# A change to a kernel

A Trainium2 kernel in raw Bass. Each change is traced through the code before it is run; then its result is given, and at the end why.

## The inputs

From the reference program:

~~~python
D_MODEL = 1024
BATCH = 1
SEQ = 256
DEPTH = 2
HEAD_DIM = 64
HGRN_WIDTH = D_MODEL // 4
HGRN_HEADS = HGRN_WIDTH // HEAD_DIM
HGRN_KEY_DIM = HEAD_DIM
HGRN_VAL_DIM = HEAD_DIM
HGRN_KEY_WIDTH = HGRN_HEADS * HGRN_KEY_DIM
HGRN_CHUNK = 64
ATTN_WIDTH = 3 * D_MODEL // 8
ATTN_HEADS = ATTN_WIDTH // HEAD_DIM
DILATED_PAIRS = ((128, 1), (512, 4), (2048, 16))
ATTN_BLOCK = 128
NUM_BUCKETS = 32
MAX_DISTANCE = 2048
SSM_WIDTH = D_MODEL - HGRN_WIDTH - ATTN_WIDTH
SSM_HEADS = SSM_WIDTH // HEAD_DIM
SSM_GROUPS = 2
SSM_STATE = 128
SSM_CONV = 4
SSM_CHUNK = 64
SSM_CONV_CH = SSM_WIDTH + 2 * SSM_GROUPS * SSM_STATE
MIX_WIDTH = HGRN_WIDTH + ATTN_WIDTH + SSM_WIDTH
IN_SIZES = (HGRN_KEY_WIDTH, HGRN_KEY_WIDTH, HGRN_WIDTH, HGRN_WIDTH, ATTN_WIDTH, ATTN_WIDTH, ATTN_WIDTH, SSM_WIDTH, SSM_CONV_CH, SSM_HEADS)
IN_COLS = 2 * HGRN_KEY_WIDTH + 2 * HGRN_WIDTH + 3 * ATTN_WIDTH + SSM_WIDTH + SSM_CONV_CH + SSM_HEADS
PEER_HEADS = 8
PEER_NKEYS = 128
PEER_DKEY = 128
def setup_inputs(seed=0):
    out = dict(first_inputs(seed))
    for name, value in second_inputs(seed + 1).items():
        if name != "x":
            out[name + "_2"] = value
    return out
def setup_inputs(seed=0):
    import zlib
    import numpy as np
    out = dict(_drawn_inputs(seed))
    spreads = {}
    factors = {'hgrn_norm_w': 5.056,
     'q_norm_w': 8.0,
     'k_norm_w': 8.0,
     'rel_bias': 2.783,
     'ssm_d': 4.402,
     'ffn_norm_w': 8.0,
     'ret_gn_2': 8.0,
     'sg_ln_2': 8.0,
     'norm_xa_2': 8.0,
     'norm_mem_2': 8.0,
     'norm_ffn_2': 3.745,
     'final_norm_2': 2.852}
    for name, (base, spread) in spreads.items():
        noise = np.random.default_rng([zlib.crc32(name.encode()), seed]).standard_normal(out[name].shape)
        drawn = base * np.exp(spread * noise) if base else spread * noise
        out[name] = jnp.asarray(drawn.astype(out[name].dtype))
    for name, factor in factors.items():
        out[name] = (out[name] * factor).astype(out[name].dtype)
    return out
~~~

## The kernel

This version passes the check below. Parts that the changes do not touch are left out, as marked.

~~~python
from collections import defaultdict
from contextlib import ExitStack, contextmanager
import numpy as np
import concourse.bass as bass
from concourse import mybir
ALU = mybir.AluOpType
ACT = mybir.ActivationFunctionType
AX = mybir.AxisListType
F32 = mybir.dt.float32
F32R = mybir.dt.float32r
U32 = mybir.dt.uint32
P = 128
T = 256
D = 1024
TT = T // P
KD = D // P
# ... lines 17 to 21 left out
HG_HEADS, AT_HEADS, SS_HEADS = 4, 6, 6
# ... lines 23 to 41 left out
STAGES = 4
GATES = T * NKEYS // 2
HELD = BLOCKS // 2
# ... lines 45 to 52 left out
OUT_SLOTS = 3
HELD_SLOTS = 4
BACK = {15 + 2 * k: k for k in range(8)}
IN2 = 3 * 256 + 2 * 256 + 2 * 512 + 512 + 3 * D
RET_HEADS, RET_V = 4, 128
D_FF = 2816
KF = D_FF // P
HYBRID_BLOCKS = [
    ("w_in", 0, KD, 0, 512), ("w_in", 0, KD, 512, 256), ("w_in", 0, KD, 768, 512), ("w_in", 0, KD, 1280, 512),
    ("w_in", 0, KD, 2560, 512), ("w_in", 0, KD, 3072, 390), ("w_in", 0, KD, 1792, 512), ("w_in", 0, KD, 2304, 256),
# ... lines 63 to 68 stand in the diff
        return [((l, "k", pair, n), "xa_k_2", l, 4 * n, 4, 256 * pair, 256) for n in range(2)]
    def values(l, half):
        return [((l, "v", half, n), "xa_v_2", l, 2 * n, 2, 512 * half, 512) for n in range(4)]
    chunks = []
    for l in range(DEPTH):
        def columns4(tag, src, c0):
            chunks.extend(((l, *tag, n), src, l, 4 * n, 4, c0, 256) for n in range(2))
        def rows2(tag, src, n, c0):
            chunks.append(((l, *tag), src, l, 2 * n, 2, c0, 512))
# ... lines 78 to 84 left out
        for half in range(2):
# ... lines 86 to 89 left out
        for half, n in ((0, 0), (0, 1), (1, 0), (1, 1), (0, 2), (0, 3), (1, 2), (1, 3)):
# ... lines 91 to 95 left out
        for half in range(2):
# ... lines 97 to 103 left out
        for half in range(2):
# ... lines 105 to 112 left out
CHUNKS = second_chunks()
AT = {c[0]: g for g, c in enumerate(CHUNKS)}
COLUMNS = {"w_in": IN1, "w_out": D, "peer_w_query": D, "w_in_2": IN2, "w_a_out_2": D, "w_b_out_2": D, "w_c_out_2": D,
# ... lines 116 to 133 left out
class Steps:
    def __init__(self, before=None):
        self.known = before
        self.marks, self.per, self.turns, self.semaphores = {}, {}, {}, {}
class Program:
# ... lines 139 to 141 left out
    def count(self, name=None, stream=None):
        counted = stream or self.own_name
        self.counts[counted] += 1
        if name:
            name = self.named(name)
            assert name not in self.steps.marks, name
            self.steps.marks[name] = (counted, [(loop, base[counted]) for loop, _, base in self.path],
                                      self.counts[counted])
        return self.steps.semaphores[counted], 16 if stream else 1
    def mark(self, name):
        self.steps.marks[self.named(name)] = (self.own_name, [(loop, base[self.own_name]) for loop, _, base in self.path],
                                              self.counts[self.own_name])
# ... lines 154 to 164 left out
        self.steps.turns[name] = turns
# ... lines 166 to 176 left out
        semaphore = self.steps.semaphores[counted]
        if known is None:
            return semaphore, 1
        mine = {name: i for name, i, _ in self.path}
# ... lines 181 to 197 left out
    def at(self, name, back=0):
        if self.steps.known is None:
            return self.steps.semaphores["dma_start"], 1
        marks = self.steps.known.marks
        if self.named(name) in marks:
            return self.value(*marks[self.named(name)], back)
        last = [f"{name}@hybrid{DEPTH - 1}"]
        return self.value(*marks[next(k for k in (name, *last) if k in marks)], back)
    def mine(self, lag=0):
        loops = [(loop, base[self.own_name]) for loop, _, base in self.path]
        return self.value(self.own_name, loops, self.counts[self.own_name] - lag)
# ... lines 209 to 233 left out
        at = 2 * (T + P) + REL + n * P
# ... lines 235 to 238 left out
        at = h * (T + P)
# ... lines 240 to 242 left out
    at = 4 * (T + P)
# ... lines 244 to 248 left out
    return {"common": common, "hybrid_const": hybrid, "second_const": second}
def build(nc, dram, out, steps):
    ctx = ExitStack()
    with ctx:
# ... lines 253 to 259 stand in the diff
            pass
        HT_LO = sb("h_t_lo", [P, KD, T], F32R)
        with nc.sbuf_tensor("ring_lo", [P, RAW_SLOTS, CHUNK_SIZE], F32R) as RAW_LO:
            pass
        RING = sb("ring", [P, 2, 4096])
        RAW = RING[:, :, :].rearrange("p a (b n) -> p (a b) n", n=CHUNK_SIZE)
        COMMON = sb("common_sb", [P, N_COMMON])
        with nc.sbuf_tensor("hot_second0", [P, GROUP, 2, P], F32R) as HOT2_EVEN:
            pass
        with nc.sbuf_tensor("h_t_expert", [P, KD, T], F32R) as HT_EXPERT:
            pass
        PHASE = sb("phase_sb", [P, max(N_PHASE_CONST, KD * T)])
# ... lines 272 to 274 left out
        with nc.sbuf_tensor("one_hot", [P, 3072], F32) as ONE:
            pass
        with nc.sbuf_tensor("hot_first", [P, 2, GROUP, P], F32R) as HOT1, \
                nc.sbuf_tensor("hot_mask", [P, GROUP, P], F32) as MASK:
            pass
        with nc.sbuf_tensor("out_hi", [P, OUT_SLOTS, D], F32R) as OUT_HI:
# ... lines 281 to 287 left out
        with nc.sbuf_tensor("out_lo", [P, OUT_SLOTS, D], F32R) as OUT_LO:
# ... lines 289 to 291 left out
        with nc.sbuf_tensor("arena", [P, 32768], F32) as ARENA:
            pass
        with ExitStack() as second:
# ... lines 295 to 300 left out
            W_HI = over("w_hi", [P, HI_SLOTS, CHUNK_SIZE])
# ... lines 302 to 305 left out
        with nc.sbuf_tensor("held_lo", [P, HELD, 512], F32R) as HELD_LO:
            pass
        DOWN_HI, DOWN_LO = sb("down_hi", [P, 2, 2 * D], F32R), sb("down_lo", [P, 2, 2 * D], F32R)
        UP_HI, UP_LO = sb("up_hi", [P, 2, 2 * D], F32R), sb("up_lo", [P, 2, 2 * D], F32R)
        with nc.sbuf_tensor("hk_t", [P, 2, T], F32) as HK, nc.sbuf_tensor("gate_parts", [P, T, 2], F32R) as PARTS, \
                nc.sbuf_tensor("late_b", [P, 2, GROUP * 64], F32) as LATE_B:
            pass
        with nc.sbuf_tensor("held_hi", [P, HELD_SLOTS, 512], F32R) as HELD_HI:
            pass
        HT_HI = sb("h_t_hi", [P, KD, T], F32R)
        PS = ctx.enter_context(nc.psum_tensor("ps", [P, 8, 512], F32))
# ... lines 317 to 331 left out
        SCR = split(SCR_, "p (t d) -> p t d", t=TT)
# ... lines 333 to 345 left out
        (MIX, BIAS, DT, DC, CD, HANK, QKT, SUM, RISE, GRAM, CROSS, RESET), _ = carve(
            mix_at, TT * D, AT_HEADS * (T + P), 6 * T, T, TT * 64, AT_HEADS * T, 6 * T, 2 * T, 2 * T, 4 * T, 2 * T, 2 * T)
# ... lines 348 to 360 left out
        SC = split(SC, "p (t c n) -> p t c n", t=TT, c=HC)
# ... lines 362 to 371 left out
        (SPAR, _, MT, MK, MV, _, Z3, YA, QKVG, ZG, GT, MER, QKR, QKT2, DM, MEMW), _ = carve(
            after_scr, N_SPAR, KD * T, KD * T, KD * T, TT * D, HI_SLOTS * CHUNK_SIZE, N_Z3, 2 * T, TT * 1536,
            TT * 512, TT * 3 * D, TT * D, TT * 512, 4 * T, 4 * (T + P), DEPTH * KD)
# ... lines 375 to 383 left out
        QKVG, ZG, GT, QKR, R, VN, YC = (split(a, "p (t n) -> p t n", t=TT) for a in (QKVG, ZG, GT, QKR, R, VN, YC))
# ... lines 385 to 392 left out
        def hpar(name, a=0, b=None):
            o, n = HYBRID_PARAMS[name]
            return HPAR[:, o + a:o + (n if b is None else b)]
# ... lines 396 to 398 left out
        def weight_block(sp, blocks, tag, l, j):
            name, k0, k, c0, w = blocks[j]
            if j >= 2:
                sp.e.wait_ge(*sp.at(f"{tag}{j - 2}_mm"))
            for half in range(2):
                kk = k // 2
                first = half * kk
                view = ring(j, k, w)[:, first:first + kk, :]
                cols = COLUMNS[name]
# ... lines 408 to 413 stand in the diff
                ap = bass.AP(tensor=dram["peer_down"].tensor, offset=l * (NKEYS * NKEYS * D) + b * (2 * P * D),
                             ap=[[D, P], [P * D, 2], [1, D]])
                view = RING[:, slot, 0:n].rearrange("p (j n) -> p j n", j=2)
            else:
                ap = bass.AP(tensor=dram["peer_up"].tensor, offset=l * (NKEYS * NKEYS * D) + b * (2 * D),
                             ap=[[NKEYS * D, P], [1, n]])
                view = RING[:, slot, n:2 * n]
            sp.e.dma_start(view, ap).then_inc(*sp.count(name, f"dma_{which}{slot}"))
# ... lines 422 to 446 left out
        def norm_scalar(a, tag, src, ready):
            for name in ready:
                a.e.wait_ge(*a.at(name))
            for t in range(TT):
                a.e.activation(SCR[:, t, :], src[:, t, :], ACT.Square, accum_out=STAT[:, 48 + t:49 + t]) \
                    .then_inc(*a.count(f"{tag}_sq{t}"))
            a.e.wait_ge(*a.at(f"{tag}_ms"))
            a.e.activation(STAT[:, 52:54], STAT[:, 50:52], ACT.Sqrt).then_inc(*a.count(f"{tag}_sd"))
        def norm_vector(v, tag, src):
            v.e.wait_ge(*v.at(f"{tag}_sq1"))
            v.e.tensor_scalar(STAT[:, 50:52], STAT[:, 48:50], 1.0 / D, EPS, ALU.mult, ALU.add) \
                .then_inc(*v.count(f"{tag}_ms"))
            v.e.wait_ge(*v.at(f"{tag}_sd"))
            v.e.reciprocal(STAT[:, 54:56], STAT[:, 52:54]).then_inc(*v.count())
            v.e.wait_ge(*v.mine())
            for t in range(TT):
                v.e.tensor_scalar(SCR[:, t, :], src[:, t, :], STAT[:, 54 + t:55 + t], None, ALU.mult) \
                    .then_inc(*v.count(f"{tag}_xn{t}"))
        def spin(pe, n, bank):
            for _ in range(n):
                pe.e.matmul(PS[:, bank, 0:T], IDENT, COMMON[:, 0:T], start=True, stop=True)
        def turn_tensor(pe, tag, src, nk, ready, free=(), turns=0):
            for name in free:
                pe.e.wait_ge(*pe.at(name))
            spin(pe, turns, 7)
            for t in range(TT):
                pe.e.wait_ge(*pe.at(ready[t]))
                for k0 in range(0, nk, 4):
                    kn = min(4, nk - k0)
                    for k in range(k0, k0 + kn):
                        m = pe.e.transpose(PS[:, 4 + 2 * t + k0 // 4, (k - k0) * P:(k - k0 + 1) * P],
                                           src[:, t, k * P:(k + 1) * P], IDENT)
                    m.then_inc(*pe.count(f"{tag}_t{t}{k0 // 4}"))
        def turn_vector(v, tag, dst, nk, weight):
            for t in range(TT):
                for k0 in range(0, nk, 4):
                    kn = min(4, nk - k0)
                    v.e.wait_ge(*v.at(f"{tag}_t{t}{k0 // 4}"))
                    src = PS[:, 4 + 2 * t + k0 // 4, 0:kn * P].rearrange("p (k n) -> p k n", k=kn)
                    to = dst[:, k0:k0 + kn, t * P:(t + 1) * P]
                    name = f"{tag}_done" if t == TT - 1 and k0 + 4 >= nk else None
                    if weight is None:
                        v.e.tensor_copy(to, src).then_inc(*v.count(name))
                    else:
                        w = weight[:, k0:k0 + kn].unsqueeze(2).broadcast_to([P, kn, P])
                        v.e.tensor_tensor(to, src, w, ALU.mult).then_inc(*v.count(name))
        def product(pe, tag, blocks, j, kind, src, bank, free=(), first=True, last=True):
            _, _, k, _, w = blocks[j]
            pe.e.wait_ge(*pe.at(f"{tag}{j}_in"))
            for name in free:
                pe.e.wait_ge(*pe.at(name))
            W = ring(j, k, w)
            if kind == "tokens":
                for t in range(TT):
                    for c0 in range(0, w, 512):
                        cw = min(512, w - c0)
                        b = bank + (t if w <= 512 else 2 * t + c0 // 512)
                        for kc in range(k):
                            m = pe.e.matmul(PS[:, b, 0:cw], src[:, kc, t * P:(t + 1) * P], W[:, kc, c0:c0 + cw],
                                            start=first and kc == 0, stop=last and kc == k - 1)
            else:
                for c in range(-(-w // P)):
                    cw = min(P, w - c * P)
                    for kc in range(k):
                        m = pe.e.matmul(PS[0:cw, bank + c // 2, (c % 2) * T:(c % 2 + 1) * T],
                                        W[:, kc, c * P:c * P + cw], src[:, kc, :], start=kc == 0, stop=kc == k - 1)
            m.then_inc(*pe.count(f"{tag}{j}_mm"))
        def block_pieces(block):
            _, _, _, c0, w = block
            n = TT * w // 256 if c0 < 2560 else -(-w // P)
            return [(i, i == n - 1) for i in range(n)]
        def product_piece(pe, blocks, j, kind, n):
            _, _, k, _, w = blocks[j]
# ... lines 520 to 549 left out
        def hybrid_scalar(a, l):
# ... lines 551 to 558 left out
            for t in range(TT):
                a.e.activation(HV[:, t, :], PS[:, 2 + t, 0:HG_W], ACT.Copy).then_inc(*a.count("h1_ev" if t else None))
# ... lines 561 to 570 left out
            def tokens_out(j):
                _, _, _, c0, w = HYBRID_BLOCKS[j]
                a.e.wait_ge(*a.at(f"h{j}_mm"))
                for t in range(TT):
                    a.e.activation(U[:, t, c0 - 768:c0 - 768 + w], PS[:, 2 * (j % 2) + t, 0:w], ACT.Copy) \
                        .then_inc(*a.count(f"h{j}_ev" if t else None))
            def channels_out(j):
                a.e.wait_ge(*a.at(f"h{j}_mm"))
# ... lines 579 to 595 left out
            for s in (0, 64):
                a.e.activation(grams[s:s + 32, :, :, s + 32:s + 64],
                               PS[s:s + 32, 6:8, :].rearrange("p i (n t) -> p i n t", t=P)[:, :, :, s + 32:s + 64],
                               ACT.Copy).then_inc(*a.count("merge32" if s else None))
# ... lines 600 to 611 left out
            a.e.activation(DT[0:SS_HEADS, 0, :], PS[0:SS_HEADS, 3, T:2 * T], ACT.Copy).then_inc(*a.count("h5_ev"))
# ... lines 613 to 616 left out
            a.e.activation(STAT[0:SS_HEADS, 56:57], hpar("a_log")[0:SS_HEADS], ACT.Exp).then_inc(*a.count("dt_log"))
# ... lines 618 to 624 left out
            for n in range(5):
                a.e.wait_ge(*a.at(f"pt{n}"))
                w = min(4, 18 - 4 * n) * P
                a.e.activation(PT.rearrange("p h k t -> p (h k t)")[:, n * 512:n * 512 + w], PS[:, 4 + n % 4, 0:w],
                               ACT.Copy).then_inc(*a.count(f"pt{n}_ev"))
            tokens_out(6)
            a.e.wait_ge(*a.at("conv"))
            for c in range(CONV_TILES):
                a.e.activation(XC[:, c, :], XC[:, c, :], ACT.Silu, bias=hpar("conv_b", c, c + 1)) \
                    .then_inc(*a.count(f"xc{c}"))
            tokens_out(7)
            a.e.wait_ge(*a.mine())
# ... lines 637 to 645 stand in the diff
                    h = 4 * (j - 10) + 2 * b
                    a.e.activation(PQ[:, h:h + 2, :].rearrange("p h t -> p (h t)"), PS[:, 2 * (j % 2) + b, :],
                                   ACT.Copy).then_inc(*a.count(f"h{j}_ev" if b else None))
            for t in range(TT):
                a.e.wait_ge(*a.at(f"key_mm{t}"))
                for b in range(4):
                    to = SC[:, t, :, :].rearrange("p (h c) n -> p h c n", c=2)[:, 4 * (b % 2):4 * (b % 2) + 4, b // 2, :]
                    a.e.activation(to, PS[:, 4 * t + b, :].rearrange("p (h n) -> p h n", h=4), ACT.Copy) \
# ... lines 654 to 671 left out
            def gates_high(s):
                if s // 2 >= STAGES and s % 2 == 0:
                    a.e.wait_ge(*a.at(f"late_out{s // 2 - STAGES}"))
                a.e.wait_ge(*a.at(f"sum{s}"))
                a.e.activation(early_gates(s), gate_sums(s, 0, 0), ACT.Copy).then_inc(*a.count())
                a.e.activation(late_of(s), gate_sums(s, 0, 1), ACT.Copy).then_inc(*a.count(f"high{s}"))
# ... lines 678 to 694 left out
            def high(which, slot, name):
                to = DOWN_HI if which == "down" else UP_HI
                a.e.activation(to[:, slot, :], raw(which, slot), ACT.Copy).then_inc(*a.count(name))
            def up_high(b, j):
# ... lines 699 to 703 left out
                a.e.activation(OUT_HI[:, out_slot(b, j), :], up_raw(b, j), ACT.Copy).then_inc(*a.count(f"up_hi{b}{j}"))
            for b in range(HELD):
# ... lines 706 to 708 left out
                if b + 1 in SPLIT:
# ... lines 710 to 713 left out
                    a.e.activation(held_slot(b + 1), act_of(b + 1), ACT.Copy).then_inc(*a.count(f"held_hi{b + 1}"))
                    up_high(b + 1, 1)
                if b == HELD - 10:
                    a.e.activation(HT_EXPERT[:, :, :], HT[:, :, :], ACT.Copy).then_inc(*a.count("ht_hi"))
                if b in (HELD - 7, HELD - 4):
                    slot = int(b == HELD - 4)
                    a.e.wait_ge(*a.at("out_mm151"))
                    a.e.wait_ge(*a.at(f"down_in{HELD + slot}"))
# ... lines 722 to 727 left out
            def coef_high(b, name):
                a.e.activation(COEF_HI[:, b, :], GELU[:, b, :], ACT.Copy).then_inc(*a.count(name))
# ... lines 730 to 767 left out
        def hybrid_tensor(pe, l):
# ... lines 769 to 777 left out
            def piece(j, n):
                i, last = block_pieces(HYBRID_BLOCKS[j])[n]
                if n == 0:
                    pe.e.wait_ge(*pe.at(f"h{j}_in"))
                    pe.e.wait_ge(*pe.at(f"h{j - 2}_ev"))
                m = product_piece(pe, HYBRID_BLOCKS, j, "channels" if j in (4, 5) else "tokens", i)
                if last:
                    m.then_inc(*pe.count(f"h{j}_mm"))
# ... lines 786 to 899 left out
            for h in range(AT_HEADS):
                v = [U[:, t, 1024 + HEAD * h:1024 + HEAD * (h + 1)] for t in range(TT)]
                o = slice(h * HEAD, (h + 1) * HEAD)
# ... lines 903 to 907 left out
            spin(pe, 7, 3)
            pe.e.wait_ge(*pe.at("dec_bc"))
            pe.e.wait_ge(*pe.at("xdt"))
            for h in range(SS_HEADS):
                o = slice(h * HEAD, (h + 1) * HEAD)
                pe.e.matmul(PS[:, 0, o], DEC[:, h, 0:P], XDT[:, 0, o], start=True, stop=True)
                pe.e.matmul(PS[:, 1, o], DEC[:, h, P:T], XDT[:, 0, o], start=True, stop=False)
# ... lines 915 to 927 stand in the diff
                for h in range(PEER_HEADS):
                    for c in range(2):
                        r = 64 * c
                        m = pe.e.matmul(PS[:, 4 * t + 2 * c + h // 4, (h % 4) * P:(h % 4 + 1) * P],
                                        PQ[r:r + 64, h, t * P:(t + 1) * P], KEYS[r:r + 64, :], start=True, stop=True)
                m.then_inc(*pe.count(f"key_mm{t}"))
            def out_half(b, coefficients, j, first):
                for t in range(TT):
                    for half in range(2):
                        at = 2 * D + j * D + half * 512
                        m = pe.e.matmul(PS[:, 2 * t + half, :], coefficients[:, t * P:(t + 1) * P],
                                        RING[:, b, at:at + 512], start=first, stop=False, skip_group_check=True)
# ... lines 940 to 978 left out
            for b in range(HELD):
                for j in range(2):
                    if b in SPLIT:
                        pe.e.wait_ge(*pe.at(f"held_lo{b}"))
                        pe.e.wait_ge(*pe.at(f"up_lo{b}{j}"))
                        for t in range(TT):
                            o = slice(j * T + t * P, j * T + (t + 1) * P)
                            hi, lo = held_slot(b)[:, o], HELD_LO[:, b, o]
                            for half in range(2):
                                c = slice(half * 512, (half + 1) * 512)
                                w_hi, w_lo = OUT_HI[:, out_slot(b, j), c], OUT_LO[:, out_slot(b, j), c]
                                for x, w in ((hi, w_hi), (hi, w_lo), (lo, w_hi)):
                                    m = pe.e.matmul(PS[:, 2 * t + half, :], x, w, start=False, stop=False,
                                                    skip_group_check=True)
# ... lines 993 to 1043 left out
        def hybrid_vector(v, l):
# ... lines 1045 to 1179 left out
            v.e.tensor_reduce(STAT[:, 6:12], SCORE1, AX.X, ALU.max, negate=True).then_inc(*v.count())
# ... lines 1181 to 1186 left out
            v.e.tensor_reduce(STAT[:, 0:6], SCORE0, AX.X, ALU.max, negate=True).then_inc(*v.count("at_max"))
# ... lines 1188 to 1222 left out
            for h in range(SS_HEADS):
# ... lines 1224 to 1226 left out
                v.e.scalar_tensor_tensor(DEC[:, h, T:T + P], row[:, P:T], CD[:, 1, h:h + 1], mask[:, T:T + P],
                                         ALU.subtract, ALU.add) \
                    .then_inc(*v.count("dec" if h == SS_HEADS - 1 else None))
            v.e.wait_ge(*v.at("xs_t"))
            for t in range(TT):
# ... lines 1232 to 1234 left out
                v.e.tensor_tensor(XSK[:, t, :].rearrange("p (h d) -> p h d", d=HEAD), x,
                                  bc(hpar("d_skip"), HEAD), ALU.mult).then_inc(*v.count("xdt" if t else None))
# ... lines 1237 to 1241 left out
                    .then_inc(*v.count("at_mix" if t else None))
            v.e.wait_ge(*v.at("dec_exp"))
            v.e.wait_ge(*v.at("bc"))
            for g in range(GROUPS):
# ... lines 1246 to 1251 stand in the diff
                    .then_inc(*v.count("ss_read" if t else None))
            v.e.wait_ge(*v.mine())
            v.e.wait_ge(*v.at("z_silu"))
            v.e.tensor_tensor(XSK, XSK, SZ, ALU.mult).then_inc(*v.count())
# ... lines 1256 to 1258 left out
            v.e.tensor_reduce(STAT[:, 16:20], XDT.rearrange("p t (g n) -> p (t g) n", g=GROUPS), AX.X, ALU.add) \
                .then_inc(*v.count())
            rstd("ss", 4, SS_W // GROUPS, 16, 24)
            for t in range(TT):
                v.e.tensor_tensor(MIX[:, t, HG_W + AT_W:D].rearrange("p (g n) -> p g n", g=GROUPS),
# ... lines 1264 to 1274 stand in the diff
            def gates_low(s):
                v.e.wait_ge(*v.at(f"high{s}"))
                v.e.tensor_tensor(early_gates(s), gate_sums(s, 1, 0), early_gates(s), ALU.add).then_inc(*v.count())
                v.e.tensor_tensor(late_of(s), gate_sums(s, 1, 1), late_of(s), ALU.add).then_inc(*v.count(f"low{s}"))
# ... lines 1279 to 1318 left out
            def low(which, slot, name):
                hi, lo = (DOWN_HI, DOWN_LO) if which == "down" else (UP_HI, UP_LO)
                v.e.tensor_tensor(lo[:, slot, :], raw(which, slot), hi[:, slot, :].bitcast(F32), ALU.subtract) \
                    .then_inc(*v.count(name))
            for b in range(HELD):
                if b + 1 in SPLIT:
                    up_low(b + 1, 0)
                    v.e.wait_ge(*v.at(f"held_hi{b + 1}"))
                    v.e.tensor_tensor(HELD_LO[:, b + 1, :], act_of(b + 1), held_slot(b + 1).bitcast(F32),
                                      ALU.subtract).then_inc(*v.count(f"held_lo{b + 1}"))
# ... lines 1329 to 1335 left out
                if b in (HELD - 7, HELD - 4):
                    slot = int(b == HELD - 4)
                    v.e.wait_ge(*v.at(f"down_hi_first{slot}"))
# ... lines 1339 to 1373 left out
        def add_to_x(v, tag, blocks, js):
            for j in js:
                c0 = blocks[j][3]
                v.e.wait_ge(*v.at(f"{tag}{j}_mm"))
                for t in range(TT):
                    x = X[:, t, c0:c0 + 512]
                    v.e.tensor_tensor(x, PS[:, 2 * (j % 2) + t, :], x, ALU.add) \
                        .then_inc(*v.count(f"{tag}{j}_ev" if t else None))
        def top_keys(v, t):
# ... lines 1383 to 1435 left out
            v.e.tensor_tensor(U1, C, ROW, ALU.subtract).then_inc(*v.count())
# ... lines 1437 to 1445 left out
            for c in range(2):
# ... lines 1447 to 1453 left out
                v.e.tensor_reduce(HKR[:, t, c, :], E3, AX.X, ALU.add).then_inc(*v.count())
# ... lines 1455 to 1481 left out
        def load_chunk(sp, g):
            _, src, l, k0, k, c0, w = CHUNKS[g]
            if g >= RAW_SLOTS:
                sp.e.wait_ge(*sp.at(f"c{g - RAW_SLOTS}_mm"))
            cols = COLUMNS[src]
            ap = bass.AP(tensor=dram[src].tensor, offset=l * (ROWS.get(src, D) * cols) + k0 * P * cols + c0,
                         ap=[[cols, P], [P * cols, k], [1, w]])
            sp.e.dma_start(RAW[:, g % RAW_SLOTS, :].rearrange("p (k w) -> p k w", w=w), ap) \
                .then_inc(*sp.count(f"c{g}_in", f"dma_w{g % RAW_SLOTS}"))
        def split_scalar(a, g):
            a.e.wait_ge(*a.at(f"c{g}_in"))
            if g >= HI_SLOTS:
                a.e.wait_ge(*a.at(f"c{g - HI_SLOTS}_mm"))
            a.e.activation(W_HI[:, g % HI_SLOTS, :], RAW[:, g % RAW_SLOTS, :], ACT.Copy).then_inc(*a.count(f"c{g}_hi"))
        def split_vector(v, g):
            v.e.wait_ge(*v.at(f"c{g}_hi"))
            v.e.tensor_tensor(RAW_LO[:, g % RAW_SLOTS, :], RAW[:, g % RAW_SLOTS, :],
# ... lines 1499 to 1506 stand in the diff
                    .then_inc(*a.count(f"{tag}_sq{t}{half}"))
        def norm_root(a, tag):
            a.e.wait_ge(*a.at(f"{tag}_ms"))
            a.e.activation(STAT[:, 52:54], STAT[:, 50:52], ACT.Sqrt).then_inc(*a.count(f"{tag}_sd"))
        def norm_high(a, tag):
            for t, half in PIECES:
                a.e.wait_ge(*a.at(f"{tag}_m{t}{half}"))
                a.e.activation(HT_HI[:, 4 * half:4 * half + 4, t * P:(t + 1) * P],
                               HT[:, 4 * half:4 * half + 4, t * P:(t + 1) * P], ACT.Copy) \
                    .then_inc(*a.count(f"{tag}_h{t}{half}"))
        def norm_scale(v, tag):
            v.e.wait_ge(*v.at(f"{tag}_sq11"))
            v.e.tensor_tensor(STAT[:, 50:52], STAT[:, 44:46], STAT[:, 46:48], ALU.add).then_inc(*v.count())
            v.e.wait_ge(*v.mine())
            v.e.tensor_scalar(STAT[:, 50:52], STAT[:, 50:52], 1.0 / D, EPS, ALU.mult, ALU.add) \
                .then_inc(*v.count(f"{tag}_ms"))
            v.e.wait_ge(*v.at(f"{tag}_sd"))
            v.e.reciprocal(STAT[:, 54:56], STAT[:, 52:54]).then_inc(*v.count())
            v.e.wait_ge(*v.mine())
            for t, half in PIECES:
                o = slice(half * 512, (half + 1) * 512)
                v.e.tensor_scalar(SCR[:, t, o], X[:, t, o], STAT[:, 54 + t:55 + t], None, ALU.mult) \
                    .then_inc(*v.count(f"{tag}_xn{t}{half}"))
        def norm_turn(pe, tag, banks, free=()):
            for name in free:
                pe.e.wait_ge(*pe.at(name))
            for t, half in PIECES:
                pe.e.wait_ge(*pe.at(f"{tag}_xn{t}{half}"))
                for k in range(4):
# ... lines 1536 to 1542 stand in the diff
                v.e.tensor_tensor(HT[:, 4 * half:4 * half + 4, t * P:(t + 1) * P],
                                  PS[:, banks[t] + half, :].rearrange("p (k n) -> p k n", k=4), w, ALU.mult) \
                    .then_inc(*v.count(f"{tag}_m{t}{half}"))
# ... lines 1546 to 1552 stand in the diff
            low(*PIECES[0])
            scaled(*PIECES[2])
            low(*PIECES[1])
            scaled(*PIECES[3])
            low(*PIECES[2])
            low(*PIECES[3])
        def add_half(v, name, bank, half, last):
            v.e.wait_ge(*v.at(last))
            for t in range(TT):
                x = X[:, t, half * 512:(half + 1) * 512]
# ... lines 1563 to 1604 left out
        def second_scalar(a):
# ... lines 1606 to 1611 left out
            def out_of_bank(to, bank, name, func=ACT.Copy):
                a.e.activation(to, PS[:, bank, :], func).then_inc(*a.count(name))
# ... lines 1614 to 1623 left out
            def mem_high(l, ready):
                for t, half in PIECES:
                    o = (slice(None), slice(4 * half, 4 * half + 4), slice(t * P, (t + 1) * P))
                    a.e.wait_ge(*a.at(ready(t, half)))
                    a.e.activation(MT_HI[o], MT[o], ACT.Copy).then_inc(*a.count(f"mt{l}_h{t}{half}"))
            for l in range(DEPTH):
# ... lines 1630 to 1657 left out
                for j in MIXED:
# ... lines 1659 to 1670 left out
                    if j == 13:
                        a.e.wait_ge(*a.at(f"conv{l}"))
                        a.e.activation(YA_HI[:, :, :], YA, ACT.Copy).then_inc(*a.count(f"ya{l}_hi"))
                    if j == 14:
                        upto(l, "s", 13, 3)
                        for t in range(TT):
                            o = (slice(None), slice(0, 4), slice(t * P, (t + 1) * P))
                            a.e.wait_ge(*a.at(f"rr{l}_m{t}"))
                            a.e.activation(BRANCH_HI[o], RT[o], ACT.Copy).then_inc(*a.count(f"rr{l}_h{t}"))
# ... lines 1680 to 1684 left out
                    to, c0, func = ((QKVG, 0, ACT.Copy) if j == 6 else (QKVG, 512, ACT.Copy) if j == 7 else
# ... lines 1686 to 1773 left out
        def second_tensor(pe):
            HEAD_IN = (HT_HI, HT_LO)
            def channels(key, bank, x=HEAD_IN, free=()):
                g, n = AT[key], key[-1]
                pe.e.wait_ge(*pe.at(f"c{g}_lo"))
                for name in free:
                    pe.e.wait_ge(*pe.at(name))
                hi, lo = chunk_view(g, 256, W_HI[:, g % HI_SLOTS, :]), chunk_view(g, 256, RAW_LO[:, g % RAW_SLOTS, :])
# ... lines 1782 to 1787 left out
                m.then_inc(*pe.count(f"c{g}_mm"))
            def tokens(key, bank, k0, first, last, x=HEAD_IN, free=()):
                g = AT[key]
                pe.e.wait_ge(*pe.at(f"c{g}_lo"))
                for name in free:
                    pe.e.wait_ge(*pe.at(name))
                hi, lo = chunk_view(g, 512, W_HI[:, g % HI_SLOTS, :]), chunk_view(g, 512, RAW_LO[:, g % RAW_SLOTS, :])
# ... lines 1795 to 1801 left out
                m.then_inc(*pe.count(f"c{g}_mm"))
# ... lines 1803 to 1821 left out
            for l in range(DEPTH):
# ... lines 1823 to 1946 left out
                def heads(h):
                    wait(f"ptx{l}{h}_ev", f"v{l}{h // 2}_ev")
# ... lines 1949 to 2012 left out
        def branch(pe, l, tag, half, n, bank, first, last, x, free):
            g = AT[l, tag, half, n]
            pe.e.wait_ge(*pe.at(f"c{g}_lo"))
            for name in free:
                pe.e.wait_ge(*pe.at(name))
            hi, lo = chunk_view(g, 512, W_HI[:, g % HI_SLOTS, :]), chunk_view(g, 512, RAW_LO[:, g % RAW_SLOTS, :])
# ... lines 2019 to 2024 left out
            m.then_inc(*pe.count(f"c{g}_mm"))
        def second_vector(v):
# ... lines 2027 to 2035 left out
            def center(tag, src, dst, n, at):
# ... lines 2037 to 2051 left out
                for i in range(n):
                    v.e.tensor_scalar(dst(i), src(i), MER[:, 0, 640 + 2 * i:641 + 2 * i],
                                      STAT[:, sd + i:sd + i + 1], ALU.subtract, ALU.mult).then_inc(*v.count())
# ... lines 2055 to 2079 left out
            for l in range(DEPTH):
# ... lines 2081 to 2091 left out
                v.e.wait_ge(*v.at(f"ax{l}_ev"))
# ... lines 2093 to 2108 left out
                v.e.wait_ge(*v.at(f"ab{l}_ev"))
# ... lines 2110 to 2121 left out
                v.e.wait_ge(*v.at(f"s{l}6_ev"))
# ... lines 2123 to 2130 left out
                for t in range(TT):
                    to = QKR[:, t, :].rearrange("p (g c n) -> p g c n", g=8, c=2)
# ... lines 2133 to 2137 left out
                for t in range(TT):
                    v.e.wait_ge(*v.at(f"rq{l}_t{t}"))
                    v.e.tensor_copy(QKT2[:, :, t * P:(t + 1) * P], PS[:, 4 + t, :].rearrange("p (k n) -> p k n", k=4)) \
                        .then_inc(*v.count(f"rq{l}_{t}"))
# ... lines 2142 to 2147 left out
                v.e.wait_ge(*v.at(f"s{l}9_ev"))
# ... lines 2149 to 2157 left out
                v.e.wait_ge(*v.at(f"s{l}8_ev"))
# ... lines 2159 to 2167 left out
                v.e.wait_ge(*v.at(f"ya{l}_hi"))
                v.e.tensor_tensor(BRANCH_LO[:, 0:2, :], YA, YA_HI[:, :, :].bitcast(F32), ALU.subtract) \
                    .then_inc(*v.count(f"ya{l}_lo"))
# ... lines 2171 to 2176 left out
                for t in range(TT):
                    o = (slice(None), slice(0, 4), slice(t * P, (t + 1) * P))
                    v.e.wait_ge(*v.at(f"rr{l}_h{t}"))
                    v.e.tensor_tensor(BRANCH_LO[:, 2:6, t * P:(t + 1) * P], RT[o], BRANCH_HI[o].bitcast(F32),
                                      ALU.subtract).then_inc(*v.count(f"rr{l}_l{t}"))
# ... lines 2182 to 2188 left out
                def gated(n, half, *key):
                    upto(l, *key)
                    v.e.wait_ge(*v.at(done(l, *key)))
                    v.e.wait_ge(*v.at(f"s{l}{10 + 2 * n + half}_ev"))
# ... lines 2193 to 2201 left out
                def merged_low(half, *key):
                    upto(l, *key)
                    for t in range(TT):
                        o = (slice(None), slice(4 * half, 4 * half + 4), slice(t * P, (t + 1) * P))
                        v.e.wait_ge(*v.at(f"mg{l}_h{t}{half}"))
                        v.e.tensor_tensor(HT_LO[o], PS[:, MERGE_BANKS[half] + t, :].rearrange("p (k n) -> p k n", k=4),
                                          HT_HI[o].bitcast(F32), ALU.subtract).then_inc(*v.count(f"mg{l}_l{t}{half}"))
# ... lines 2209 to 2223 left out
                def softmax(h, *key):
# ... lines 2225 to 2227 left out
                    v.e.tensor_reduce(STAT[:, c:c + 2], PS[:, 4 + h, :].rearrange("p (t m) -> p t m", t=TT),
                                      AX.X, ALU.max, negate=True).then_inc(*v.count())
# ... lines 2230 to 2263 left out
                for n in range(D_FF // 256):
# ... lines 2265 to 2272 left out
                    v.e.tensor_tensor(wide(FF_LO[:, 2 * n:2 * n + 2, :]), FF[:, n % 2, :],
                                      wide(FF_HI[:, 2 * n:2 * n + 2, :]).bitcast(F32), ALU.subtract) \
# ... lines 2275 to 2280 left out
        def _(eng):
            sp = Program(eng, "sync", steps)
            eng.dma_start(X[:, :, :], dram["x"].rearrange("b (t p) d -> p (b t) d", p=P)) \
                .then_inc(*sp.count(None, "dma_start"))
            eng.dma_start(COMMON[:, :], dram["common"]).then_inc(*sp.count(None, "dma_start"))
            eng.dma_start(PHASE[0:BUCKETS, 0:REL], dram["hybrid_const"][0:BUCKETS, 2 * (T + P):2 * (T + P) + REL]) \
                .then_inc(*sp.count(None, "dma_start"))
            eng.dma_start(STAT[0:BUCKETS, 0:AT_HEADS], dram["rel_bias"]).then_inc(*sp.count(None, "dma_start"))
            eng.dma_start(LB[:, 0:4], dram["lower_bounds"]).then_inc(*sp.count("start_in", "dma_start"))
# ... lines 2290 to 2300 stand in the diff
                    peer_block(sp, "down", b, b, l, f"down_in{b}")
                    peer_block(sp, "up", b, b, l, f"up_in{b}")
                for b in range(2, HELD + 2):
                    sp.e.wait_ge(*sp.at(f"act_mm{b - 2}"))
                    peer_block(sp, "down", b, b % 2, l, f"down_in{b}")
                    i = b - 2 - LEAD
                    for n in range(LATE_BY[i - 1] if i > 0 else 0, LATE_BY[i] if i >= 0 else 0):
                        sp.e.wait_ge(*sp.at(f"low{2 * n + 1}"))
                        sp.e.dma_start(late_gates[:, n * GROUP * 64:(n + 1) * GROUP * 64], late_stage(n)) \
                            .then_inc(*sp.count(f"late_out{n}", f"dma_late{n % STAGES}"))
                for b in range(2, HELD):
                    for j in range(2):
                        sp.e.wait_ge(*sp.at(f"up_lo{b - 2}{j}" if b - 2 in SPLIT else f"out_mm{b - 2}{j}"))
                        ap = bass.AP(tensor=dram["peer_up"].tensor, offset=l * (NKEYS * NKEYS * D) + b * (2 * D) + j * D,
                                     ap=[[NKEYS * D, P], [1, D]])
# ... lines 2316 to 2342 left out
        def _(eng):
# ... lines 2344 to 2347 left out
            eng.dma_start(bias_rows, SCR[0:AT_HEADS, 0, 0:REL]).then_inc(*p.count("bias_out", "dma_bias_out"))
# ... lines 2349 to 2351 left out
        def _(eng):
# ... lines 2353 to 2365 left out
        def _(eng):
# ... lines 2367 to 2375 left out
        def _(eng):
# ... lines 2377 to 2392 left out
            eng.tensor_tensor(LB[:, 10:12], LB[:, 6:8], LB[:, 6:8], ALU.subtract).then_inc(*v.count())
            eng.tensor_tensor(LB[:, 12:14], LB[:, 6:8], LB[:, 8:10], ALU.add).then_inc(*v.count())
            v.e.wait_ge(*v.mine())
            eng.tensor_tensor(LB[:, 12:14], LB[:, 12:14], LB[:, 6:8], ALU.subtract).then_inc(*v.count())
# ... lines 2397 to 2407 left out
def layouts(i):
# ... lines 2409 to 2419 left out
    parts = {
        "attn_norm": columns(i["attn_norm_w"]), "ffn_norm": columns(i["ffn_norm_w"]),
        "mix_norm": columns(np.concatenate([np.tile(i["hgrn_norm_w"], (1, HG_HEADS)),
# ... lines 2423 to 2439 left out
def kernel(**inputs):
# ... lines 2441 to 2443 left out
    def program(steps):
        nc = bacc.Bacc("TRN2", target_bir_lowering=False, num_devices=1, dynamic_dma_scratch_size=4096)
        dram = {k: nc.dram_tensor(f"in_{k}", v.shape, F32, kind="ExternalInput").ap() for k, v in arrays.items()}
# ... lines 2447 to 2454 left out
~~~

## The check

Each version is built for the chip and then run in the instruction-level simulator with its race detector on. The run must end, and the outputs must be finite and agree with the reference within bounds. A version can fail by a data race, a semaphore race, a deadlock, NaN or inf, wrong values, a read of memory that it has not written, or a refusal by the build. The simulator fills memory that was never written with NaN and refuses most reads of bytes that still belong to an earlier tile.

## Change 1, to the kernel above

~~~diff
--- before.py
+++ after.py
@@ -63,6 +63,7 @@
     ("w_out", 0, KD, 0, 512), ("w_out", 0, KD, 512, 512),
     ("peer_w_query", 0, KD, 0, 512), ("peer_w_query", 0, KD, 512, 512),
 ]
+FIRST_SPLIT = 8
 HI_SLOTS, RAW_SLOTS, CHUNK_SIZE = 4, 8, 1024
 def second_chunks():
     def keys(l, pair):
@@ -253,7 +254,7 @@
         def sb(name, shape, dt=F32):
             return ctx.enter_context(nc.sbuf_tensor(name, shape, dt))
         for name in ("vector", "scalar", "tensor", "pool", *(f"dma_w{n}" for n in range(RAW_SLOTS)), "dma_down0", "dma_down1", "dma_up0",
-                     "dma_up1", "dma_start", "dma_const", "dma_params", "dma_bias_out", "dma_bias_in", "dma_out", "dma_spill", "dma_back", *(f"dma_late{n}" for n in range(STAGES))):
+                     "dma_up1", "dma_start", "dma_const", "dma_params", "dma_bias_out", "dma_bias_in", "dma_out", "dma_spill", "dma_front0", "dma_front1", "dma_back", *(f"dma_late{n}" for n in range(STAGES))):
             steps.semaphores[name] = ctx.enter_context(nc.semaphore(name))
         X = sb("x_res", [P, TT, D])
         with nc.sbuf_tensor("h_t", [P, KD, T], F32) as HT:
@@ -408,6 +409,56 @@
                 ap = bass.AP(tensor=dram[name].tensor, offset=l * (D * cols) + (k0 + first) * P * cols + c0,
                              ap=[[cols, P], [P * cols, kk], [1, w]])
                 sp.e.dma_start(view, ap).then_inc(*sp.count(f"{tag}{j}_in" if half else None, f"dma_w{j % 2}"))
+        def split_block(sp, l, j, n):
+            name, _, _, c0, w = HYBRID_BLOCKS[j]
+            cols, slot = COLUMNS[name], 4 * (j % 2) + n
+            ap = bass.AP(tensor=dram[name].tensor, offset=l * (D * cols) + 2 * n * P * cols + c0,
+                         ap=[[cols, P], [P * cols, 2], [1, w]])
+            sp.e.dma_start(RAW[:, slot, :].rearrange("p (k w) -> p k w", w=w), ap) \
+                .then_inc(*sp.count(f"h{j}c{n}_in", f"dma_w{slot}" if slot > 1 else f"dma_front{slot}"))
+        def front_hi(j, n):
+            slot = (4 * (j - FIRST_SPLIT) + n) % 6
+            return (OUT_HI, OUT_LO)[slot // 3][:, slot % 3, :]
+        def front_high(a, j, *ns):
+            for n in ns:
+                g = 4 * (j - FIRST_SPLIT) + n
+                a.e.wait_ge(*a.at(f"h{j}c{n}_in"))
+                if g >= 6:
+                    a.e.wait_ge(*a.at(f"h{FIRST_SPLIT + (g - 6) // 4}c{(g - 6) % 4}_mm"))
+                a.e.activation(front_hi(j, n), RAW[:, 4 * (j % 2) + n, :], ACT.Copy).then_inc(*a.count(f"h{j}c{n}_hi"))
+        def front_low(v, j, *ns):
+            for n in ns:
+                v.e.wait_ge(*v.at(f"h{j}c{n}_hi"))
+                slot = 4 * (j % 2) + n
+                v.e.tensor_tensor(RAW_LO[:, slot, :], RAW[:, slot, :], front_hi(j, n).bitcast(F32), ALU.subtract) \
+                    .then_inc(*v.count(f"h{j}c{n}_lo"))
+        def front_tokens(pe, j, tag, x):
+            for n in range(4):
+                pe.e.wait_ge(*pe.at(f"{tag}_l1{n // 2}"))
+                pe.e.wait_ge(*pe.at(f"h{j}c{n}_lo"))
+                hi, lo = (w.rearrange("p (k w) -> p k w", w=512) for w in (front_hi(j, n), RAW_LO[:, 4 * (j % 2) + n, :]))
+                for t in range(TT):
+                    o = slice(t * P, (t + 1) * P)
+                    for kc in range(2):
+                        for i, (y, w) in enumerate(((x[0], hi), (x[0], lo), (x[1], hi))):
+                            m = pe.e.matmul(PS[:, 2 * (j % 2) + t, :], y[:, 2 * n + kc, o], w[:, kc, :],
+                                            start=n == 0 and kc == 0 and i == 0, stop=n == 3 and kc == 1 and i == 2)
+                m.then_inc(*pe.count(f"h{j}c{n}_mm"))
+            pe.mark(f"h{j}_mm")
+        def front_channels(pe, j, tag, x):
+            for n in range(4):
+                pe.e.wait_ge(*pe.at(f"{tag}_l1{n // 2}"))
+                pe.e.wait_ge(*pe.at(f"h{j}c{n}_lo"))
+                hi, lo = (w.rearrange("p (k w) -> p k w", w=512) for w in (front_hi(j, n), RAW_LO[:, 4 * (j % 2) + n, :]))
+                for c in range(4):
+                    for kc in range(2):
+                        for i, (w, y) in enumerate(((hi, x[0]), (hi, x[1]), (lo, x[0]))):
+                            m = pe.e.matmul(PS[:, 2 * (j % 2) + c // 2, (c % 2) * T:(c % 2 + 1) * T],
+                                            w[:, kc, c * P:(c + 1) * P], y[:, 2 * n + kc, :],
+                                            start=n == 0 and c % 2 == 0 and kc == 0 and i == 0,
+                                            stop=n == 3 and kc == 1 and i == 2, skip_group_check=True)
+                m.then_inc(*pe.count(f"h{j}c{n}_mm"))
+            pe.mark(f"h{j}_mm")
         def peer_block(sp, which, b, slot, l, name=None):
             n = 2 * D
             if which == "down":
@@ -637,9 +688,19 @@
             a.e.activation(SZ, U[:, :, 1408:1792], ACT.Silu).then_inc(*a.count("z_silu"))
             a.e.wait_ge(*a.at("dec"))
             a.e.activation(SCORE, SCORE, ACT.Exp).then_inc(*a.count("dec_exp"))
+            front_high(a, 8, 0, 1, 2, 3)
+            front_high(a, 9, 0, 1)
             a.e.wait_ge(*a.at("ss_ms"))
             a.e.activation(STAT[:, 24:28], STAT[:, 16:20], ACT.Sqrt).then_inc(*a.count("ss_sd"))
-            norm_scalar(a, "n2", X, ["h9_ev"])
+            norm_high(a, "mx")
+            front_high(a, 9, 2, 3)
+            front_high(a, 10, 0, 1)
+            norm_squares(a, "n2", ["h8_x0", "h8_x1", "h9_x0", "h9_x1"], 0)
+            front_high(a, 10, 2, 3)
+            norm_squares(a, "n2", ["h8_x0", "h8_x1", "h9_x0", "h9_x1"], 1)
+            norm_root(a, "n2")
+            norm_high(a, "n2")
+            front_high(a, 11, 0, 1, 2, 3)
             for j in (10, 11):
                 a.e.wait_ge(*a.at(f"h{j}_mm"))
                 for b in range(2):
@@ -915,13 +976,13 @@
                 m = pe.e.matmul(PS[:, 1, o], DEC[:, h, T:T + P], XDT[:, 1, o], start=False, stop=True)
             m.then_inc(*pe.count("ss_out"))
             turn_tensor(pe, "mx", MIX, KD, ["mix", "mix"], turns=11)
-            pe.e.wait_ge(*pe.at("mx_done"))
-            for j in (8, 9):
-                product(pe, "h", HYBRID_BLOCKS, j, "tokens", HT, 2 * (j % 2), ["ss_read"])
-            turn_tensor(pe, "n2", SCR, KD, ["n2_xn0", "n2_xn1"], turns=9)
-            pe.e.wait_ge(*pe.at("n2_done"))
-            for j in (10, 11):
-                product(pe, "h", HYBRID_BLOCKS, j, "channels", HT, 2 * (j % 2), [f"h{j - 2}_ev"])
+            pe.e.wait_ge(*pe.at("ss_read"))
+            front_tokens(pe, 8, "mx", (HT_HI, HT_LO))
+            front_tokens(pe, 9, "mx", (HT_HI, HT_LO))
+            spin(pe, 7, 7)
+            norm_turn(pe, "n2", (4, 6))
+            front_channels(pe, 10, "n2", (HT_HI, HT_EXPERT))
+            front_channels(pe, 11, "n2", (HT_HI, HT_EXPERT))
             pe.e.wait_ge(*pe.at("h11_ev"))
             pe.e.wait_ge(*pe.at("params_in"))
             for t in range(TT):
@@ -1246,6 +1307,7 @@
                 d = DEC[:, 3 * g:3 * g + 3, :]
                 v.e.tensor_tensor(d, d, PS[:, 4 + 3 * g, 0:T + P].unsqueeze(1).broadcast_to([P, 3, T + P]),
                                   ALU.mult).then_inc(*v.count("dec_bc" if g else None))
+            front_low(v, 8, 0, 1, 2)
             v.e.wait_ge(*v.at("ss_out"))
             for t in range(TT):
                 v.e.tensor_tensor(XSK[:, t, :], PS[:, t, 0:SS_W], XSK[:, t, :], ALU.add) \
@@ -1264,11 +1326,20 @@
                                   XSK[:, t, :].rearrange("p (g n) -> p g n", g=GROUPS),
                                   bc(STAT[:, 24 + 2 * t:26 + 2 * t], SS_W // GROUPS), ALU.mult) \
                     .then_inc(*v.count("mix" if t else None))
-            turn_vector(v, "mx", HT, KD, hpar("mix_norm"))
-            add_to_x(v, "h", HYBRID_BLOCKS, (8, 9))
-            v.e.wait_ge(*v.mine())
-            norm_vector(v, "n2", X)
-            turn_vector(v, "n2", HT, KD, hpar("ffn_norm"))
+            norm_low(v, "mx", (4, 6), hpar("mix_norm"))
+            front_low(v, 8, 3)
+            front_low(v, 9, 0, 1, 2, 3)
+            def add(j):
+                v.e.wait_ge(*v.at(f"h{j}_mm"))
+                for t in range(TT):
+                    x = X[:, t, (j - 8) * 512:(j - 7) * 512]
+                    v.e.tensor_tensor(x, PS[:, 2 * (j % 2) + t, :], x, ALU.add).then_inc(*v.count(f"h{j}_x{t}"))
+            add(8)
+            front_low(v, 10, 0, 1, 2, 3)
+            add(9)
+            norm_scale(v, "n2")
+            norm_low(v, "n2", (4, 6), hpar("ffn_norm"), HT_EXPERT)
+            front_low(v, 11, 0, 1, 2, 3)
             for t in range(TT):
                 top_keys(v, t)
             choice_gates(v)
@@ -1499,8 +1570,10 @@
                               W_HI[:, g % HI_SLOTS, :].bitcast(F32), ALU.subtract).then_inc(*v.count(f"c{g}_lo"))
         def wide(ap):
             return ap.rearrange("p k t -> p (k t)")
-        def norm_squares(a, tag, ready):
+        def norm_squares(a, tag, ready, only=None):
             for t, half in PIECES:
+                if only not in (None, half):
+                    continue
                 a.e.wait_ge(*a.at(ready[2 * half + t]))
                 o = slice(half * 512, (half + 1) * 512)
                 a.e.activation(SCR[:, t, o], X[:, t, o], ACT.Square, accum_out=STAT[:, 44 + 2 * half + t:45 + 2 * half + t]) \
@@ -1536,7 +1609,7 @@
                     m = pe.e.transpose(PS[:, banks[t] + half, k * P:(k + 1) * P],
                                        SCR[:, t, half * 512 + k * P:half * 512 + (k + 1) * P], IDENT)
                 m.then_inc(*pe.count(f"{tag}_t{t}{half}"))
-        def norm_low(v, tag, banks, weight):
+        def norm_low(v, tag, banks, weight, to=HT_LO):
             def scaled(t, half):
                 v.e.wait_ge(*v.at(f"{tag}_t{t}{half}"))
                 w = weight[:, 4 * half:4 * half + 4].unsqueeze(2).broadcast_to([P, 4, P])
@@ -1546,7 +1619,7 @@
             def low(t, half):
                 o = (slice(None), slice(4 * half, 4 * half + 4), slice(t * P, (t + 1) * P))
                 v.e.wait_ge(*v.at(f"{tag}_h{t}{half}"))
-                v.e.tensor_tensor(HT_LO[o], HT[o], HT_HI[o].bitcast(F32), ALU.subtract) \
+                v.e.tensor_tensor(to[o], HT[o], HT_HI[o].bitcast(F32), ALU.subtract) \
                     .then_inc(*v.count(f"{tag}_l{t}{half}"))
             scaled(*PIECES[0])
             scaled(*PIECES[1])
@@ -2290,11 +2363,20 @@
             for l in sp.layers("hybrid", DEPTH):
                 sp.e.wait_ge(*sp.at("hybrid_start"))
                 for j in range(len(HYBRID_BLOCKS)):
-                    weight_block(sp, HYBRID_BLOCKS, "h", l, j)
+                    if j < FIRST_SPLIT:
+                        weight_block(sp, HYBRID_BLOCKS, "h", l, j)
                     if j == 0:
                         sp.e.wait_ge(*sp.at("bias_mm"))
                         sp.e.dma_start(PHASE[:, 0:N_HYBRID_CONST], dram["hybrid_const"]) \
                             .then_inc(*sp.count("phase_in", "dma_const"))
+                    if j < FIRST_SPLIT:
+                        continue
+                    for n in range(4):
+                        if j < FIRST_SPLIT + 2:
+                            sp.e.wait_ge(*sp.at(f"h{j - 2}_mm"))
+                        else:
+                            sp.e.wait_ge(*sp.at(f"h{j - 2}c{n}_mm"))
+                        split_block(sp, l, j, n)
                 n = len(HYBRID_BLOCKS)
                 for b in range(2):
                     sp.e.wait_ge(*sp.at(f"h{n - 2 + b}_mm"))
~~~

### Trace

1. Hunks in order.
 - `FIRST_SPLIT = 8`; two new semaphores, `dma_front0` and `dma_front1`.
 - New helpers: `split_block` (RAW slots), `front_hi` (OUT_HI/OUT_LO), `front_high`, `front_low`, `front_tokens` and `front_channels` (banks 0 to 3).
 - Scalar queue: highs for blocks 8 to 11; `norm_scalar` replaced by `norm_high("mx")`, split `norm_squares`, `norm_root`, `norm_high("n2")`.
 - PE queue: four `product` calls replaced; `turn_tensor("n2")` becomes `norm_turn` on banks 4 to 7.
 - Vector queue: lows, local `add`, `norm_scale`, `norm_low`, with `HT_EXPERT` as the n2 low part.
 - `norm_squares` gains `only`; `norm_low` gains `to`.
 - Sync queue: blocks 8 to 11 arrive as four DMAs each.

2. Chunk geometry. `RAW` is RING viewed as 8 slots of 1024 floats. Block 8 uses slots 0..3, block 9 slots 4..7, then 10 and 11 repeat. Each chunk is [128, 2, 512] = 1024 floats. Its offset `2 * n * P * cols + c0` covers k-chunks 2n and 2n+1, which are the indices `2 * n + kc` in the matmuls. Shapes and indices agree.

3. Is a RAW slot refilled too early? Blocks 8 and 9 wait for `h6_mm` and `h7_mm`, the last readers of each ring half. Block 10 chunk n waits for `h8c{n}_mm`, and block 11 for `h9c{n}_mm`. The PE waits for `h{j}c{n}_lo` first, and vector waits for `_hi`, so scalar and vector have finished too. Peer loads wait for `h10_mm` and `h11_mm`, which `pe.mark` sets at the last chunk's count. Closed.

4. DMA semaphores. Slots 0 and 1 use the front semaphores, leaving the whole-block counts of `dma_w0`/`dma_w1` alone. Slots 2..7 use their own. On `dma_w2`, block 10's increment of 16 can start only after `h8c2_mm`, which follows the wait on block 8's 16. Two DMAs in flight never share a count, which is the hazard the Trainium skill's DMA page warns about.

5. `RAW_LO` is allocated and released just before `RING`, so it lies on the same bytes. `front_low` therefore subtracts in place, element on element. Scalar read the raw bytes before `_hi`; vector overwrites them after. fp32 and fp32r are both 4 bytes, so the two patterns coincide. Closed.

6. High slots: g = 0..15 modulo 6. g=0..5 need no wait inside the layer. g=6 (block 9, n=2) waits for `h8c0_mm`; g=8 for `h8c2_mm`; g=10 for `h9c0_mm`; g=15 (block 11, n=3) for `h10c1_mm`. Each is the reader of g−6, and `//3`, `%3` stay within OUT_SLOTS = 3. The first six writes land beside attention and SSM work; what else lies under OUT_HI and OUT_LO then is partly in omitted lines between 281 and 291.

7. Can the queues block one another? Scalar does h8 all and h9 0,1, then waits `ss_ms`. Vector's early lows need only h8 0..2. The later chain:
 - Vector `norm_low("mx")` meets scalar `norm_high("mx")`, with two pieces scaled before the first low.
 - Scalar h9c2 waits for `h8c0_mm`; the PE needs `h8c0_lo` and `mx_l10`, both already earlier on vector.
 - Vector's low of h9 2,3 then proceeds, and `add(8)` follows `h8_mm`.
 - Scalar h10 0,1 wait for h8c2 and h8c3, then half-0 squares wait for `h8_x*`.
 - h10 2,3 wait for h9c0 and h9c1; all h9 lows precede `add(8)`, so the PE can finish.
 - Vector lows h10, then `add(9)`, then half-1 squares.
 - After n2, h11c2 waits for `h10c0_mm`, which needs `n2_l10` and `h10c0_lo`, both issued before vector's h11 lows.
 No cycle.

8. Norm data. `h_t` is likewise released before `HT_LO`, so HT and HT_LO are one memory. For mx, `HT_LO = HT - HT_HI` is in place, and HT is no longer needed as full values. For n2 HT must survive for the experts, which copy it with `HT_EXPERT[:, :, :], HT[:, :, :]`; the destination is accordingly `HT_EXPERT`. The n2 `scaled` writes over HT_LO wait for `n2_t`, later on PE than block 9's matmuls. Matmuls start and complete in program order per the Trainium skill's TensorE page. Closed.

9. HT_EXPERT lies on PHASE, released just before it. Could constants still be needed? PHASE receives `hybrid_const`, while `hpar("ffn_norm")` is per layer and read through HPAR. The layer-independent constants DMA does not supply it. HPAR's exact placement and any later reader of PHASE are left out. HT_HI in turn shares memory with HK, PARTS, LATE_B and HELD_HI; top keys come after `h11_ev`, which follows the last HT_HI read. Whether a carved arena buffer covers HT_HI during hybrid cannot be read, since the carve base lines are omitted.

10. RAW on one engine. The skill's VectorE page warns that DRAIN does not make same-engine reads safe. `low` waits `_h`, which followed `_m`. `norm_scale` reads X after `sq11`, which waited `h9_x1`; its three STAT steps have `v.mine()` or a cross-engine wait. Squares in order half 0, half 1 finish with (1,1), so sums in STAT 44..47 are all present. Scalar writes SCR in the squares; vector overwrites it only after `sq11`. Closed.

11. PSUM. Banks 0 and 1: `ss_read` orders block 8 after the SSM read. Blocks 10 and 11 dropped `h{j-2}_ev`, but `n2_l10` is later on vector than both adds. Banks 4..7: n2 transposes and the spin on bank 7 follow block 9, which waited `mx_l11` and hence the vector reads. No two-engine overlap is left.

12. Accumulation in `front_channels`: start only for n=0, even c, kc=0, i=0. c=0 clears bank 0's bits and sets columns 0..255. c=1 begins without start in columns 256..511, where bits are clear, so it overwrites; n=1..3 add. c=2 and 3 repeat on the next bank. The skill's PSUM page allows exactly this with disjoint columns. In tokens each t has its own bank and one start. Products hi·hi, hi·lo and lo·hi leave only the tiny lo·lo term.

13. Operand legality and names. All split matmul operands are F32R; GpSimd touches no PSUM. Removed names are `h8_ev`, `h9_ev`, `mx_done`, `n2_done`, `n2_xn0/1` and `h8..11_in`. Printed users of them were removed with them; `h10_ev` and `h11_ev` remain. A use in omitted lines would make `at` fail, but none is printed.

14. No fault follows from the printed lines. The riskiest access is the n2 low part into HT_EXPERT over PHASE, followed by HT_HI and OUT_HI writes during hybrid. The choice of a separate destination keeps HT intact, and the wait `h{FIRST_SPLIT + (g - 6) // 4}c{(g - 6) % 4}_mm` closes high-slot reuse. The remaining doubt is overlay placement in omitted lines, where a race would be the likely form. The forecast is a pass.

Verdict before the run: it passes the check (chance of passing: 66 in 100).

### Result

The version passed the check. It also gave the right result on a Trainium2 chip.

## Why change 1 passed

A near version failed with a semaphore race:

~~~text
SemaphoreRace: SP (I-85) increments semaphore 105:dma_w1 from 128 to 144 and is not ordered after PE (I-5672)'s wait for it >= 128, which can be met by SP (I-80) (incremented it to 112), SP (I-81) (incremented it to 128) and also by SP (I-81) (incremented it to 128) and this update: on hardware the wait may pass after either.
~~~

From that version to this one:

~~~diff
--- before.py
+++ after.py
@@ -255,5 +255,5 @@
             return ctx.enter_context(nc.sbuf_tensor(name, shape, dt))
         for name in ("vector", "scalar", "tensor", "pool", *(f"dma_w{n}" for n in range(RAW_SLOTS)), "dma_down0", "dma_down1", "dma_up0",
-                     "dma_up1", "dma_start", "dma_const", "dma_params", "dma_bias_out", "dma_bias_in", "dma_out", "dma_spill", "dma_back", *(f"dma_late{n}" for n in range(STAGES))):
+                     "dma_up1", "dma_start", "dma_const", "dma_params", "dma_bias_out", "dma_bias_in", "dma_out", "dma_spill", "dma_front0", "dma_front1", "dma_back", *(f"dma_late{n}" for n in range(STAGES))):
             steps.semaphores[name] = ctx.enter_context(nc.semaphore(name))
         X = sb("x_res", [P, TT, D])
@@ -416,5 +416,5 @@
                          ap=[[cols, P], [P * cols, 2], [1, w]])
             sp.e.dma_start(RAW[:, slot, :].rearrange("p (k w) -> p k w", w=w), ap) \
-                .then_inc(*sp.count(f"h{j}c{n}_in", f"dma_w{slot}"))
+                .then_inc(*sp.count(f"h{j}c{n}_in", f"dma_w{slot}" if slot > 1 else f"dma_front{slot}"))
         def front_hi(j, n):
             slot = (4 * (j - FIRST_SPLIT) + n) % 6
~~~

The change could most easily have broken at the count on `dma_w1`. `weight_block` puts two DMAs per odd block on `f"dma_w{j % 2}"`. Blocks 1, 3, 5 and 7 give 4 × 2 × 16 = 128, so 128 is the value of the PE's wait for `h7_in`. Chunk 1 of block 8 uses slot 1 and waits only for `h6_mm`. The PE can reach that mark before it waits for block 7.

In the near version this chunk also counted on `dma_w1`. That fits the message: SP (I-85) raises it from 128 to 144 and is not ordered after PE (I-5672)'s wait for 128. I-80 and I-81 are likely the two halves of block 7. Early increments from I-85 could fill the count while block 7 is still landing, which is the hazard the skill's DMA page describes for two DMAs sharing one semaphore.

The passing line is `f"dma_w{slot}" if slot > 1 else f"dma_front{slot}"`. `dma_front1` is used only by chunk 1 of blocks 8 and 10, and block 10's load waits for `h8c1_mm`. Slot 0 was less exposed: block 8 waits for `h6_mm`, after the last whole-block wait on `dma_w0` in that layer. The rule comes from the message and the DMA page.

The trace in hindsight. The forecast was right. Step 4 decided it: the front semaphores leave the whole-block counts alone. It did not recount why they are needed, namely that `h6_mm` does not order a block 8 chunk after the PE's wait for block 7 at 128, nor after the increments which that wait counts.

Step 4 is false in "Two DMAs in flight never share a count": both halves of a `weight_block` increment the same `dma_w{j % 2}`. They are safe because the wait is on their full total.

Steps 6 and 9 left overlay placement under OUT_HI, OUT_LO, PHASE and HT_HI to left-out lines, and step 10 leans on the unprinted order of `PIECES`. The simulator pass and the right result on the chip settle those doubts for this version. Step 13's list of removed names is incomplete: `n2_sq0` and `n2_sq1` go too, harmlessly, since their printed waiter `norm_vector` is no longer called for n2. Step 14 ranked the HT_EXPERT overlay above the semaphore split, which the near run shows to be the tighter spot.

To carry over. When new DMAs join a semaphore that older loads already count on, check that each new increment is ordered, for every wait on the earlier total, after that wait or after the increments it counts, not merely after the buffer's last reader.
